# Keeping two of the seven blended MLP products in PSUM across all trips, with renumbered eviction counts

A Trainium2 kernel in raw Bass, reviewed for correctness before it was run.

## The reference

~~~python
import math
import jax, jax.numpy as jnp
from jax import lax
import numpy as np
D_MODEL = 2048
BATCH = 1
SEQ = 256
DEPTH = 2
N_EVEN = (DEPTH + 1) // 2
N_ODD = DEPTH // 2
HEAD_DIM = 128
FOX_HEADS = (D_MODEL // 2) // HEAD_DIM
RET_HEADS = (D_MODEL // 2) // HEAD_DIM
FOX_WIDTH = FOX_HEADS * HEAD_DIM
RET_WIDTH = RET_HEADS * HEAD_DIM
Q_BLOCK = 128
RET_CHUNK = 128
S5_WIDTH = D_MODEL // 2
S5_GROUP = 16
S5_GROUPS = S5_WIDTH // S5_GROUP
S5_STATE = 64
CONV_WIDTH = D_MODEL // 2
CONV_K = 3
MEM_LEN = 256
XA_HEADS = 4
XA_HEAD_DIM = 128
XA_WIDTH = XA_HEADS * XA_HEAD_DIM
D_FF = 4 * D_MODEL
EVEN_IN = 3 * FOX_WIDTH + FOX_HEADS + 4 * RET_WIDTH
ODD_IN = S5_WIDTH + 3 * CONV_WIDTH
MIX_OUT = FOX_WIDTH + RET_WIDTH
EPS = 1e-6
ROPE_BASE = 10000.0
kernel_name = 'hybrid_fox_retnet_s5_shortconv_trunk'
F32 = jnp.float32
def rmsnorm(x, g):
    xf = x.astype(F32)
    y = xf * lax.rsqrt(jnp.mean(xf * xf, axis=-1, keepdims=True) + EPS)
    return (y * g.astype(F32)).astype(x.dtype)
def to_heads(t, n_heads):
    b, l, _ = t.shape
    return t.reshape(b, l, n_heads, -1).transpose(0, 2, 1, 3)
def fox_attention(q, k, v, f_logit):
    b, h, l, d = q.shape
    nq = l // Q_BLOCK
    c = jnp.cumsum(jax.nn.log_sigmoid(f_logit.astype(F32)), axis=1).transpose(0, 2, 1)
    qb = q.reshape(b, h, nq, Q_BLOCK, d).transpose(2, 0, 1, 3, 4)
    cb = c.reshape(b, h, nq, Q_BLOCK).transpose(2, 0, 1, 3)
    kpos = jnp.arange(l)
    scale = d ** -0.5
    def block(args):
        qi, ci, i = args
        s = jnp.einsum('bhqd,bhkd->bhqk', qi, k, preferred_element_type=F32) * scale
        s = s + ci[..., None] - c[:, :, None, :]
        qpos = i * Q_BLOCK + jnp.arange(Q_BLOCK)
        s = jnp.where(qpos[:, None] >= kpos[None, :], s, -jnp.inf)
        p = jax.nn.softmax(s, axis=-1)
        return jnp.einsum('bhqk,bhkd->bhqd', p.astype(v.dtype), v)
    o = lax.map(block, (qb, cb, jnp.arange(nq)))
    return o.transpose(1, 0, 3, 2, 4).reshape(b, l, h * d)
def rotary(t):
    d = t.shape[-1]
    l = t.shape[2]
    half = d // 2
    inv = ROPE_BASE ** (-jnp.arange(half, dtype=F32) / half)
    ang = jnp.arange(l, dtype=F32)[:, None] * inv[None, :]
    cos, sin = jnp.cos(ang), jnp.sin(ang)
    t1 = t[..., :half].astype(F32)
    t2 = t[..., half:].astype(F32)
    return jnp.concatenate([t1 * cos - t2 * sin, t1 * sin + t2 * cos], axis=-1).astype(t.dtype)
def retention(q, k, v):
    b, h, l, d = q.shape
    cs = RET_CHUNK
    n = l // cs
    q = rotary(q)
    k = rotary(k) * (d ** -0.5)
    log_g = jnp.log1p(-jnp.exp2(-5.0 - jnp.arange(h, dtype=F32)))
    pos = jnp.arange(cs, dtype=F32)
    diff = pos[:, None] - pos[None, :]
    dmask = jnp.where(diff >= 0, jnp.exp(log_g[:, None, None] * jnp.maximum(diff, 0.0)), 0.0)
    zeta = jnp.exp(log_g[:, None] * (cs - 1 - pos)[None, :])
    xi = jnp.exp(log_g[:, None] * (pos + 1)[None, :])
    g_chunk = jnp.exp(log_g * cs)
    qc = q.reshape(b, h, n, cs, d)
    kc = k.reshape(b, h, n, cs, d)
    vc = v.reshape(b, h, n, cs, d)
    s = jnp.einsum('bhnid,bhnjd->bhnij', qc, kc, preferred_element_type=F32) * dmask[None, :, None]
    o_intra = jnp.einsum('bhnij,bhnje->bhnie', s, vc.astype(F32))
    kv = jnp.einsum('bhnjd,hj,bhnje->nbhde', kc.astype(F32), zeta, vc.astype(F32))
    def step(r, kv_n):
        return g_chunk[None, :, None, None] * r + kv_n, r
    _, r_prev = lax.scan(step, jnp.zeros_like(kv[0]), kv)
    o_cross = jnp.einsum('bhnid,nbhde->bhnie', qc.astype(F32), r_prev) * xi[None, :, None, :, None]
    o = (o_intra + o_cross).reshape(b, h, l, d)
    mu = jnp.mean(o, axis=-1, keepdims=True)
    var = jnp.mean(jnp.square(o - mu), axis=-1, keepdims=True)
    o = (o - mu) * lax.rsqrt(var + EPS)
    return o.transpose(0, 2, 1, 3).reshape(b, l, h * d)
def s5_mixer(u, a_re, a_im, b_re, b_im, c_re, c_im, d_skip, log_step, w_glu):
    bsz, l, _ = u.shape
    uf = u.astype(F32).reshape(bsz, l, S5_GROUPS, S5_GROUP)
    lam = lax.complex(jnp.minimum(a_re.astype(F32), -1e-4), a_im.astype(F32))
    step = jnp.exp(log_step.astype(F32))
    a_bar = jnp.exp(lam * step)
    b_bar = ((a_bar - 1.0) / lam)[..., None] * lax.complex(b_re.astype(F32), b_im.astype(F32))
    bu = jnp.einsum('blgc,gpc->blgp', uf.astype(jnp.complex64), b_bar)
    a_seq = jnp.broadcast_to(a_bar, (l,) + a_bar.shape)
    def combine(e1, e2):
        a1, b1 = e1
        a2, b2 = e2
        return a1 * a2, a2 * b1 + b2
    states = jax.vmap(lambda bu_b: lax.associative_scan(combine, (a_seq, bu_b), axis=0)[1])(bu)
    c_mat = lax.complex(c_re.astype(F32), c_im.astype(F32))
    y = jnp.einsum('blgp,gcp->blgc', states, c_mat).real + d_skip.astype(F32) * uf
    y = y.reshape(bsz, l, S5_WIDTH)
    g = jax.nn.gelu(y)
    return (g * jax.nn.sigmoid(g @ w_glu.astype(F32))).astype(u.dtype)
def short_conv_mixer(h, gate_b, gate_c, conv_w):
    z = gate_c * h
    rhs = conv_w[:, None, :].astype(z.dtype)
    y = lax.conv_general_dilated(z, rhs, window_strides=(1,), padding=[(CONV_K - 1, 0)],
                                 dimension_numbers=('NWC', 'WIO', 'NWC'),
                                 feature_group_count=z.shape[-1])
    return gate_b * y
def even_mixer(xn, w_in, b_forget, w_out):
    proj = xn @ w_in
    cuts = [FOX_WIDTH, 2 * FOX_WIDTH, 3 * FOX_WIDTH, 3 * FOX_WIDTH + FOX_HEADS,
            3 * FOX_WIDTH + FOX_HEADS + RET_WIDTH, 3 * FOX_WIDTH + FOX_HEADS + 2 * RET_WIDTH,
            3 * FOX_WIDTH + FOX_HEADS + 3 * RET_WIDTH]
    fq, fk, fv, ff, rq, rk, rv, rg = jnp.split(proj, cuts, axis=-1)
    fox = fox_attention(to_heads(fq, FOX_HEADS), to_heads(fk, FOX_HEADS), to_heads(fv, FOX_HEADS), ff + b_forget)
    ret = retention(to_heads(rq, RET_HEADS), to_heads(rk, RET_HEADS), to_heads(rv, RET_HEADS))
    ret = (jax.nn.silu(rg.astype(F32)) * ret).astype(xn.dtype)
    return jnp.concatenate([fox.astype(xn.dtype), ret], axis=-1) @ w_out
def odd_mixer(xn, w_in, a_re, a_im, b_re, b_im, c_re, c_im, d_skip, log_step, w_glu, conv_w, w_out):
    proj = xn @ w_in
    cuts = [S5_WIDTH, S5_WIDTH + CONV_WIDTH, S5_WIDTH + 2 * CONV_WIDTH]
    u, h, gb, gc = jnp.split(proj, cuts, axis=-1)
    ssm = s5_mixer(u, a_re, a_im, b_re, b_im, c_re, c_im, d_skip, log_step, w_glu)
    conv = short_conv_mixer(h, gb, gc, conv_w).astype(xn.dtype)
    return jnp.concatenate([ssm, conv], axis=-1) @ w_out
def cross_attention(xn, memn, wq, wkv, wo):
    b, l, _ = xn.shape
    m = memn.shape[1]
    q = (xn @ wq).reshape(b, l, XA_HEADS, XA_HEAD_DIM)
    k, v = jnp.split(memn @ wkv, 2, axis=-1)
    k = k.reshape(b, m, XA_HEADS, XA_HEAD_DIM)
    v = v.reshape(b, m, XA_HEADS, XA_HEAD_DIM)
    s = jnp.einsum('blhd,bmhd->bhlm', q, k, preferred_element_type=F32) * (XA_HEAD_DIM ** -0.5)
    p = jax.nn.softmax(s, axis=-1)
    o = jnp.einsum('bhlm,bmhd->blhd', p.astype(v.dtype), v).reshape(b, l, XA_WIDTH)
    return o @ wo
def sq_relu_mlp(xn, w1, w2):
    return jnp.square(jax.nn.relu(xn @ w1)) @ w2
def setup_inputs(seed: int = 0) -> dict:
    key = jax.random.key(seed)
    ks = jax.random.split(key, 32)
    def nrm(k, shape, scale):
        return jax.random.normal(k, shape, F32) * scale
    def gain(k, shape):
        return 1.0 + 0.05 * jax.random.normal(k, shape, F32)
    n_idx = jnp.arange(S5_STATE, dtype=F32)
    a_im0 = jnp.broadcast_to(math.pi * n_idx, (N_ODD, S5_GROUPS, S5_STATE))
    return {
        'x': nrm(ks[0], (BATCH, SEQ, D_MODEL), 1.0),
        'mem': nrm(ks[1], (BATCH, MEM_LEN, D_MODEL), 1.0),
        'norm_mix': gain(ks[2], (DEPTH, D_MODEL)),
        'norm_xattn': gain(ks[3], (DEPTH, D_MODEL)),
        'norm_mlp': gain(ks[4], (DEPTH, D_MODEL)),
        'norm_mem': gain(ks[5], (D_MODEL,)),
        'norm_final': gain(ks[6], (D_MODEL,)),
        'ab_w_in': nrm(ks[7], (N_EVEN, D_MODEL, EVEN_IN), D_MODEL ** -0.5),
        'ab_b_forget': 3.0 + 0.1 * jax.random.normal(ks[8], (N_EVEN, FOX_HEADS), F32),
        'ab_w_out': nrm(ks[9], (N_EVEN, MIX_OUT, D_MODEL), MIX_OUT ** -0.5),
        'cd_w_in': nrm(ks[10], (N_ODD, D_MODEL, ODD_IN), D_MODEL ** -0.5),
        's5_a_re': -0.5 + 0.01 * jax.random.normal(ks[11], (N_ODD, S5_GROUPS, S5_STATE), F32),
        's5_a_im': a_im0 + 0.01 * jax.random.normal(ks[12], (N_ODD, S5_GROUPS, S5_STATE), F32),
        's5_b_re': nrm(ks[13], (N_ODD, S5_GROUPS, S5_STATE, S5_GROUP), (2 * S5_GROUP) ** -0.5),
        's5_b_im': nrm(ks[14], (N_ODD, S5_GROUPS, S5_STATE, S5_GROUP), (2 * S5_GROUP) ** -0.5),
        's5_c_re': nrm(ks[15], (N_ODD, S5_GROUPS, S5_GROUP, S5_STATE), (2 * S5_STATE) ** -0.5),
        's5_c_im': nrm(ks[16], (N_ODD, S5_GROUPS, S5_GROUP, S5_STATE), (2 * S5_STATE) ** -0.5),
        's5_d': nrm(ks[17], (N_ODD, S5_GROUPS, S5_GROUP), 1.0),
        's5_log_step': jax.random.uniform(ks[18], (N_ODD, S5_GROUPS, S5_STATE), F32,
                                          minval=math.log(1e-3), maxval=math.log(1e-1)),
        's5_w_glu': nrm(ks[19], (N_ODD, S5_WIDTH, S5_WIDTH), S5_WIDTH ** -0.5),
        'conv_w': nrm(ks[20], (N_ODD, CONV_K, CONV_WIDTH), CONV_K ** -0.5),
        'cd_w_out': nrm(ks[21], (N_ODD, MIX_OUT, D_MODEL), MIX_OUT ** -0.5),
        'xa_wq': nrm(ks[22], (DEPTH, D_MODEL, XA_WIDTH), D_MODEL ** -0.5),
        'xa_wkv': nrm(ks[23], (DEPTH, D_MODEL, 2 * XA_WIDTH), D_MODEL ** -0.5),
        'xa_wo': nrm(ks[24], (DEPTH, XA_WIDTH, D_MODEL), XA_WIDTH ** -0.5),
        'mlp_w1': nrm(ks[25], (DEPTH, D_MODEL, D_FF), D_MODEL ** -0.5),
        'mlp_w2': nrm(ks[26], (DEPTH, D_FF, D_MODEL), D_FF ** -0.5),
    }
def reference(x, mem, norm_mix, norm_xattn, norm_mlp, norm_mem, norm_final,
              ab_w_in, ab_b_forget, ab_w_out, cd_w_in,
              s5_a_re, s5_a_im, s5_b_re, s5_b_im, s5_c_re, s5_c_im, s5_d, s5_log_step, s5_w_glu,
              conv_w, cd_w_out, xa_wq, xa_wkv, xa_wo, mlp_w1, mlp_w2):
    memn = rmsnorm(mem, norm_mem)
    h = x
    for layer in range(DEPTH):
        xn = rmsnorm(h, norm_mix[layer])
        if layer % 2 == 0:
            e = layer // 2
            mix = even_mixer(xn, ab_w_in[e], ab_b_forget[e], ab_w_out[e])
        else:
            o = layer // 2
            mix = odd_mixer(xn, cd_w_in[o], s5_a_re[o], s5_a_im[o], s5_b_re[o], s5_b_im[o],
                            s5_c_re[o], s5_c_im[o], s5_d[o], s5_log_step[o], s5_w_glu[o],
                            conv_w[o], cd_w_out[o])
        h = h + mix.astype(h.dtype)
        xa = cross_attention(rmsnorm(h, norm_xattn[layer]), memn, xa_wq[layer], xa_wkv[layer], xa_wo[layer])
        h = h + xa.astype(h.dtype)
        ff = sq_relu_mlp(rmsnorm(h, norm_mlp[layer]), mlp_w1[layer], mlp_w2[layer])
        h = h + ff.astype(h.dtype)
    return rmsnorm(h, norm_final)
_drawn_inputs = setup_inputs
def setup_inputs(seed=0):
    import zlib
    import numpy as np
    out = dict(_drawn_inputs(seed))
    spreads = {}
    factors = {'norm_xattn': 8.0,
     'norm_mem': 5.629,
     'ab_b_forget': 23.907,
     's5_a_re': 64.0,
     's5_a_im': 47.704,
     's5_b_re': 64.0,
     's5_b_im': 64.0,
     's5_c_re': 64.0,
     's5_c_im': 64.0,
     's5_log_step': 56.36}
    for name, (base, spread) in spreads.items():
        noise = np.random.default_rng([zlib.crc32(name.encode()), seed]).standard_normal(out[name].shape)
        drawn = base * np.exp(spread * noise) if base else spread * noise
        out[name] = __import__('jax').numpy.asarray(drawn.astype(out[name].dtype))
    for name, factor in factors.items():
        out[name] = (out[name] * factor).astype(out[name].dtype)
    return out
~~~

## The kernel before

This version passed the check below.

Parts that the change does not touch are left out, as marked.

~~~python
from contextlib import ExitStack
import concourse.bass as bass
import numpy as np
from concourse import mybir
F32 = mybir.dt.float32
F32R = mybir.dt.float32r
BF16 = mybir.dt.bfloat16
I32 = mybir.dt.int32
ACT = mybir.ActivationFunctionType
ALU = mybir.AluOpType
AX = mybir.AxisListType
P = 128
D = 2048
L = 256
TOK = L // P
NB = 512
BLOCKS = D // NB
FF = 4 * D
EPS = 1e-6
HD = 128
HALVES = 8
RING = 4
CHUNK = 1024
CHUNKS = FF // CHUNK
G, GC, ST = 64, 16, 64
Q = G // 2
T8 = 8
J = L // T8
GW = T8 * GC
NEG = -1.0e30
MIX, XAT, MLP, MEM = 0, 32, 64, 96
class Place:
    def __init__(self):
        self.n, self.reg, self.rates = {}, None, {}
    def at(self, what, plus=0, by=1):
        v = (self.n.get(what, 0) + plus) // by
        if self.reg is None or not self.rates.get(what):
            return v
        return self.reg * (self.rates[what] // by) + v
# ... lines 40 to 62 left out
Q_ORDER = [(0, 0), (1, 0), (2, 0), (0, 1), (1, 1), (2, 1), (3, 0), (3, 1)]
Q_DONE = [Q_ORDER.index((hh, 1)) + 1 for hh in range(4)]
UNIT_BLOCKS = {"full": 1, "wide": 1, "pair": 2, "seq": 2, "mixed": 4, "heads": 2, "query": 2}
STEP_RATES = {"half": 32, "unit": 4, "block": 8, "hid": 4}
S_BEHIND = {(0, 5): (("p6", 0),), (0, 7): (("p6", 1),),
            (1, 1): (("p5", 0), ("p5", 1)), (1, 3): (("p4", 0), ("p4", 1)),
            (1, 5): (("p7", 0), ("p7", 1)), (1, 7): (("p3", 0), ("p3", 1)),
            (2, 1): (("p1", 0),), (2, 3): (("p1", 1),), (2, 5): (("p2", 0),), (2, 7): (("p2", 1),)}
S_SLOT = {"p1": 0, "p5": 0, "p7": 1, "p2": 2, "p4": 2, "p6": 3, "p3": 3}
S_KT = {"p1": (0, 0), "p2": (4, 0), "p4": (4, 1), "p6": (8, 0), "p7": (8, 1), "p3": (12, 0), "p5": (12, 1)}
# ... lines 73 to 84 left out
PLACE_OF, CHUNK_HALVES = half_places()
FIRST_HALVES = 2 * HALVES + CHUNK_HALVES - PLACE_OF[2, 0]
def trunk(nc, x, mem, norm_final, ab_w_in, ab_b_forget,
# ... lines 88 to 90 left out
    with ctx:
        def sb(name, shape, dt=F32):
            return ctx.enter_context(nc.sbuf_tensor(name, shape, dt))
        def sem(name):
            return ctx.enter_context(nc.semaphore(name))
# ... lines 96 to 116 left out
        A_SIZE = 11200
# ... lines 118 to 168 left out
        YB, Y_FIRST = 4, 12
        CB = J // T8
        SCAN_STEPS = T8 - 1 + 2 * (CB - 1)
        UT0 = view(0, 2112, "p (r q j) -> p r q j", r=2, q=Q)
        UT = UT0[:, :, :, 1:J + 1]
        S = view(2112, 2048, "p (r j q) -> p r j q", r=2, q=Q)
# ... lines 175 to 201 left out
        acc = ctx.enter_context(nc.psum_tensor("acc", [P, 4, NB], F32))
        tp = ctx.enter_context(nc.psum_tensor("tp", [P, 2, NB], F32))
        at = ctx.enter_context(nc.psum_tensor("at", [P, 2, NB], F32))
        fp_d = nc.dram_tensor("fp_d", [T8, Q, 2, P], F32, kind="Internal").ap()
        et_d = nc.dram_tensor("et_d", [P, Q, 2, GW], F32, kind="Internal").ap()
        ca_d = nc.dram_tensor("ca_d", [2, P, Q, GW], F32, kind="Internal").ap()
        k_d = nc.dram_tensor("k_d", [GC, G, 240], F32, kind="Internal").ap()
        u_d = nc.dram_tensor("u_d", [2, Q * GC, L], F32, kind="Internal").ap()
        r_d = nc.dram_tensor("r_d", [1, L], F32, kind="Internal").ap()
        kv_d = nc.dram_tensor("kv_d", [2, P, 1024], F32, kind="Internal").ap()
        t_d = nc.dram_tensor("t_d", [P, G, GW], F32, kind="Internal").ap()
        c_d = nc.dram_tensor("c_d", [8, L], F32, kind="Internal").ap()
        y_d = nc.dram_tensor("y_d", [2, L, Q * GC], F32, kind="Internal").ap()
# ... lines 215 to 274 left out
        s_in = [sem(f"s_in{n}") for n in range(4)]
        t_sum, form_sum, form_hi, form_ready, s_free = (sem(n) for n in (
            "t_sum", "form_sum", "form_hi", "form_ready", "s_free"))
        par_of = {n: i for i, n in enumerate((
            "lre", "lim", "ls", "step", "k", "r", "e", "mag", "th", "ph", "sin", "cos",
            "t1", "t2", "t3", "t4"))}
        E_UNITS = [("rq", 0), ("rk", 0), ("rv", 0), ("rg", 0), ("rq", 1), ("rk", 1), ("rv", 1),
                   ("rg", 1), ("fq", 0), ("fk", 0), ("fv", 0), ("fq", 1), ("fk", 1), ("fv", 1)]
        FW = 1024
        E_COL = {"fq": 0, "fk": FW, "fv": 2 * FW, "rq": 3 * FW + 8, "rk": 4 * FW + 8,
                 "rv": 5 * FW + 8, "rg": 6 * FW + 8}
        O_UNITS = [("u", 0), ("u", 1), ("h", 0), ("gc", 0), ("gb", 0), ("h", 1), ("gc", 1), ("gb", 1)]
        O_KIND = ["wide", "heads"] + 6 * ["full"]
        O_COL = {"u": 0, "h": 1024, "gb": 2048, "gc": 3072}
        OUT_ORDER = (2, 3, 0, 1)
        TAB_CHUNKS = (3, 4, 5, 6)
        FACTOR_T, STORE_T = 4, 16
        DVE_T = [32 + 6 * k - 2 for k in range(16)]
        CHUNK_T = [32 + 6 * k + 1 for k in range(16)]
        SIN_T = 29
        X8_T, SCAN_T, Y_T = 25, 39, 53
        SWAP_T = (49, 51, 52)
        SCALE = float(HD) ** -0.5
# ... lines 298 to 303 left out
        OB = 4 + 14 + 4 + 2 + 4 + 8 * CHUNKS - 1
        BLEND_AT = HALVES * (4 + 14 + 4 + 2 + 4 * CHUNKS + 8 + 2 + 1 + 2 + 2)
        BLEND_END = BLEND_AT + FIRST_HALVES + (CHUNKS - 2) * CHUNK_HALVES + PLACE_OF[2, 0]
# ... lines 307 to 335 left out
        def _(sp):
            p = Place()
            p.n = {"half": 0, "unit": 0}
            def slab(i, src, first=False):
                if not first:
                    sp.wait_ge(lo_ready, p.at("half", 2 * i + 2 - 8))
                sp.dma_start(raw[:, i], src.rearrange("(k p) n -> p k n", p=P)).then_inc(raw_landed[i], 16)
            def load(kind, w, cols, order=(0, 1, 2, 3), row0=0, first=False, hook=None, freed=None):
                for i in range(RING):
                    if freed is not None:
                        sp.wait_ge(lo_ready, p.at("half", freed[i]))
                        first = True
# ... lines 348 to 354 left out
                    if kind == "heads":
                        if not first:
                            sp.wait_ge(lo_ready, p.at("half", 2 * i + 2 - 8))
                        sp.dma_start(raw[:, i].rearrange("p a (b n) -> p (a b) n", b=2),
# ... lines 359 to 365 left out
                    if kind == "mixed" and i < 2:
                        if not first:
                            sp.wait_ge(lo_ready, p.at("half", 2 * i + 2 - 8))
                        for b in range(2):
# ... lines 370 to 501 left out
            def mlp_blend():
# ... lines 503 to 507 left out
                def own_loads(row0, again):
                    def hook(i):
                        if i == 0:
                            if again is None:
                                sp.wait_ge(half_used, BLEND_AT)
                            else:
                                sp.wait_ge(lo_ready, p.at("half", PLACE_OF["p5", 1] + 1))
                            s_load(0, row0, 0)
                        if i == 1:
                            if again is not None:
                                sp.wait_ge(t_sum, p.at("s", 1) * 8)
                                s_load(3, again + NB, 1)
                                sp.wait_ge(lo_ready, p.at("half", PLACE_OF["p4", 1] + 1))
                            s_load(2, row0 + NB, 0)
                        if i == 2:
                            if again is not None:
                                sp.wait_ge(lo_ready, p.at("half", PLACE_OF["p7", 1] + 1))
                            s_load(1, row0, 1)
                        if i == 3:
                            if again is not None:
                                sp.wait_ge(lo_ready, p.at("half", PLACE_OF["p3", 1] + 1))
                            s_load(3, row0 + NB, 1)
                    return hook
# ... lines 531 to 561 left out
        def _(pe):
# ... lines 563 to 565 left out
            def first_unit(src, tok, after):
                hi, lo = src
                for i, (blk, kt0, opens, closes) in enumerate(plan("full")):
                    w = i % RING
                    parts = [(acc[:, 2 * blk + t, :], kk, slice(t * P, (t + 1) * P))
# ... lines 571 to 573 left out
                    for a, kk, c in parts:
                        pe.matmul(a, hi[:, kt0 + kk, c], whi[:, w, kk], start=opens and kk == 0, stop=False)
                    for kk in range(2):
                        wait_tp_read(pe, tok.pop(kt0 + kk))
# ... lines 578 to 587 left out
            def unit(kind, src, tok, after=None, order=(0, 1, 2, 3), kbase=0):
                hi, lo = src
                for i, (blk, kt0, opens, closes) in enumerate(plan(kind, order, kbase)):
                    par = (p.n["block"] + blk) % 2
                    if opens and p.n["block"] + blk >= 2:
                        pe.wait_ge(acc_free[par], p.at("block", blk, by=2))
                    pe.wait_ge(lo_ready, p.at("half", i + 1))
                    w = (p.n["half"] + i) % RING
                    for kk in range(2):
                        if kt0 + kk in tok:
                            wait_tp_read(pe, tok.pop(kt0 + kk))
                        for t in range(TOK):
                            a = acc[:, 2 * par + t, :]
                            xh, xl = (s[:, kt0 + kk, t * P:(t + 1) * P] for s in (hi, lo))
                            pe.matmul(a, xh, whi[:, w, kk], start=opens and kk == 0, stop=False)
                            pe.matmul(a, xh, wlo[:, w, kk], start=False, stop=False)
                            last = pe.matmul(a, xl, whi[:, w, kk], start=False, stop=closes and kk == 1)
# ... lines 605 to 610 left out
            def final_pair(tok):
                hi, lo = yt
                steps = plan("pair")
                def half(i, t):
                    blk, kt0, opens, closes = steps[i]
                    par = (p.n["block"] + blk) % 2
                    for kk in range(2):
                        a = acc[:, 2 * par + t, :]
                        xh, xl = (s[:, kt0 + kk, t * P:(t + 1) * P] for s in (hi, lo))
                        w = (p.n["half"] + i) % RING
                        pe.matmul(a, xh, whi[:, w, kk], start=opens and kk == 0, stop=False)
                        pe.matmul(a, xh, wlo[:, w, kk], start=False, stop=False)
                        last = pe.matmul(a, xl, whi[:, w, kk], start=False, stop=closes and kk == 1)
# ... lines 624 to 650 left out
            def transpose_block(src, tok=None, kt0=0):
                tokens = []
                for b in range(2):
# ... lines 654 to 659 left out
                    tokens.append(token)
                    if tok is not None:
                        tok[kt0 + 2 * b] = tok[kt0 + 2 * b + 1] = token
                return tokens
# ... lines 664 to 924 left out
            def wide_unit(tok, after):
                n0, par_ = p.n["at"], p.n["block"] % 2
                banks = [at[:, (n0 + d) % 2, :] for d in range(2)] + [acc[:, 2 * par_ + d, :] for d in range(2)]
                for i in range(HALVES):
# ... lines 929 to 933 left out
                    for hh, o in enumerate(banks):
# ... lines 935 to 939 left out
                        narrow_first = i > 0 and hh % 2 == 1
                        for narrow in (narrow_first, not narrow_first):
                            closes = i == 7 and narrow != narrow_first
                            for kk in range(2):
# ... lines 944 to 958 left out
            def hidden_unit(tok, after, paired=True):
# ... lines 960 to 977 left out
                def narrow(i):
                    pe.wait_ge(lo_ready, p.at("half", i + 1))
                    for kk in range(8):
                        last = pe.matmul(head(i)[:, 0:L], split_weights(wlo, "heads", i)[:, kk, :],
                                         x2[:, 0, 8 * (i // 4) + kk, :],
                                         start=False, stop=i >= 4 and not narrow_first(i) and kk == 7)
                    return last
                for i in range(0, HALVES, 2):
# ... lines 986 to 1062 left out
                pe.wait_ge(t_in[b], 16 * (k // 4 + 1))
                bank = open_at()
                assert p.n["at"] == at_before_y + k
                parts = [(q, s, bank[J * (2 * q + s):J * (2 * q + s + 1), 0:GW]) for q in range(2) for s in range(2)]
                for q, s, o in parts:
                    mm(o, S[:, s, :, 2 * k + q], CAb[b][:, s, q, :], True, False)
                for q, s, o in parts:
                    last = mm(o, UT[:, s, 2 * k + q, :], Tc[b][:, s, q, :], False, True)
                close_at(last)
            def s5_steps(t):
                if 0 <= t - X8_T - 2 < 8 and (t - X8_T) % 2:
                    s5_x(t - X8_T - 3)
                    s5_x(t - X8_T - 2)
                if 0 <= t - Y_T < 16 and (t - Y_T) % 2 == 0:
                    s5_y(t - Y_T)
                    s5_y(t - Y_T + 1)
            def conv_steps(o, i):
                prev = O_UNITS[o - 1] if 0 < o <= 8 else None
                if prev and prev[0] == "gc" and i == 2:
                    wait_freed(pe, p, 1)
                    transpose_block(hn)
                if prev and prev[0] == "gb" and i == 1:
                    wait_freed(pe, p, 1)
                    transpose_block(onat, y_tok, 8 + 4 * prev[1])
            def odd_after(o, i):
                if o == 0:
                    after_pairs(i)
                conv_steps(o, i)
                s5_steps(8 * o + i)
            wide_unit(x_tok, lambda i: odd_after(0, i))
            hidden_unit(x_tok, lambda i: odd_after(1, i))
            for o in range(2, 8):
                unit("full", xt, x_tok, lambda i, o=o: odd_after(o, i))
            def conv_out(i):
                odd_after(9, i)
                if i in (4, 5):
                    b = i - 4
                    pe.wait_ge(ge_ready, b + 1)
                    transpose_block(yy[:, :, b * NB:(b + 1) * NB], x_tok, 4 * b)
            def gated(b):
                pe.wait_ge(ssm_ready, b + 1)
                transpose_block(sg[:, :, b * NB:(b + 1) * NB], y_tok, 4 * b)
            unit("pair", yt, y_tok, lambda i: odd_after(8, i), kbase=8)
            unit("pair", yt, y_tok, conv_out, kbase=8)
            unit("seq", xt, x_tok, lambda i: gated(0) if i == 6 else None)
            unit("pair", yt, y_tok, lambda i: gated(1) if i == 1 else None)
            def last_out(i):
                if i == 0:
                    h_block(0, 2)
                if i == 2:
                    h_block(1, 1)
            unit("pair", yt, y_tok, last_out)
            attention_and_out(1, lambda i: h_block(2 + i, 2 - i) if i < 2 else None)
            s_banks = {"p1": at[:, 0, :], "p6": at[:, 0, :], "p7": at[:, 0, :], "p5": at[:, 1, :], "p3": at[:, 1, :],
                       "p2": tp[:, 0, :], "p4": tp[:, 1, :]}
            def s_half(name, j, first=False):
                kt, t = S_KT[name]
                o, w = s_banks[name], p.n["half"] % RING
                if j == 0:
                    if name == "p1" and not first:
                        pe.wait_ge(s_free, p.at("s") * 7 - 1)
                    elif name == "p6":
                        pe.wait_ge(form_ready, p.at("s") * 2 + 1)
                        pe.wait_ge(s_free, p.at("s") * 7 + 1)
                    elif name == "p5":
                        pe.wait_ge(form_ready, p.at("s") * 2 + 2)
                    elif name == "p7":
                        pe.wait_ge(s_free, p.at("s") * 7 + 3)
                    elif name == "p3":
                        pe.wait_ge(s_free, p.at("s") * 7 + 4)
                pe.wait_ge(lo_ready, p.at("half", 1))
                opens, joins = name in ("p1", "p2", "p4", "p5"), name in ("p6", "p7", "p3")
                for kk in range(2):
                    xh, xl = (v[:, kt + 2 * j + kk, t * P:(t + 1) * P] for v in yt)
                    pe.matmul(o, xh, whi[:, w, kk], start=opens and j == 0 and kk == 0, stop=False,
                              skip_group_check=joins)
                    pe.matmul(o, xh, wlo[:, w, kk], start=False, stop=False, skip_group_check=joins)
                    last = pe.matmul(o, xl, whi[:, w, kk], start=False, stop=j == 1 and kk == 1,
                                     skip_group_check=joins)
                last.then_inc(half_used, 1)
                p.bump("half")
            def hidden_blend(u):
                b0 = p.n["block"]
                def head(i):
                    return acc[:, 2 * ((b0 + i % 4 // 2) % 2) + i % 2, :]
                def wide(i):
                    if i in (0, 2):
                        pe.wait_ge(acc_free[(b0 + i // 2) % 2], p.at("block", i // 2, by=2))
                    pe.wait_ge(hi_ready, p.at("half", i % 2 + 1))
                    for kk in range(8):
                        last = pe.matmul(head(i).rearrange("p (a n) -> p a n", a=2),
                                         split_weights(whi, "heads", p.n["half"] + i % 2)[:, kk, :],
                                         x2[:, :, 8 * (i // 4) + kk, :],
                                         start=i < 4 and kk == 0, stop=i >= 6 and kk == 7)
                    return last
                def narrow(i):
                    pe.wait_ge(lo_ready, p.at("half", i % 2 + 1))
                    for kk in range(8):
                        last = pe.matmul(head(i)[:, 0:L], split_weights(wlo, "heads", p.n["half"] + i % 2)[:, kk, :],
                                         x2[:, 0, 8 * (i // 4) + kk, :], start=False, stop=i in (4, 5) and kk == 7)
                    return last
                for i in range(0, HALVES, 2):
                    one, two = (narrow, wide) if i == 6 else (wide, narrow)
                    one(i)
                    one(i + 1)
                    two(i).then_inc(half_used, 1)
                    two(i + 1).then_inc(half_used, 1)
                    p.bump("half", 2)
                    for name, j in behind(u, i + 1):
                        s_half(name, j)
                p.bump("unit")
                p.bump("block", 2)
            def pair_blend(tok, first=False):
                for i, (blk, kt0, opens, closes) in enumerate(plan("pair")):
                    par, w = (p.n["block"] + blk) % 2, p.n["half"] % RING
                    if opens:
                        pe.wait_ge(acc_free[par], p.at("block", blk, by=2))
                    pe.wait_ge(lo_ready, p.at("half", 1))
                    for kk in range(2):
                        if kt0 + kk in tok:
                            wait_tp_read(pe, tok.pop(kt0 + kk))
                        for t in range(TOK):
                            a = acc[:, 2 * par + t, :]
                            xh, xl = (v[:, kt0 + kk, t * P:(t + 1) * P] for v in yt)
                            pe.matmul(a, xh, whi[:, w, kk], start=opens and kk == 0, stop=False)
                            pe.matmul(a, xh, wlo[:, w, kk], start=False, stop=False)
                            last = pe.matmul(a, xl, whi[:, w, kk], start=False, stop=closes and kk == 1)
                    last.then_inc(half_used, 1)
                    p.bump("half")
                    for name, j in behind(2, i):
                        s_half(name, j, first)
                p.bump("unit")
# ... lines 1195 to 1220 left out
        def _(act):
# ... lines 1222 to 1229 left out
            def split(i, kind):
                if p.n["unit"] == 0 and i in (0, 2):
                    act.wait_ge(raw_second if i else raw_first, 16)
                elif i % 2 == 0 or (p.n["unit"] == 0 and i in (1, 3)):
                    loads = p.bump(f"slab{i // 2}", 2 if kind == "query" or kind == "mixed" and i < 4 else 1)
                    act.wait_ge(raw_landed[i // 2], loads * 16)
                if p.n["half"] + i >= RING or p.reg is not None:
                    act.wait_ge(half_used, p.at("half", i - RING + 1))
                act.activation(split_weights(whi, kind, p.n["half"] + i), half_weights(raw, kind, i), ACT.Copy)\
# ... lines 1239 to 1315 left out
            def s5_tables(t):
                if t - 4 == FACTOR_T:
                    at_copy(lambda bank: [(fput, bank)])
                if t - 4 not in CHUNK_T:
                    return
                k = CHUNK_T.index(t - 4)
# ... lines 1322 to 1701 left out
            def s_split(name, j):
                n = S_SLOT[name]
                if j == 0 and name in ("p1", "p2"):
                    act.wait_ge(s_in[n], p.at("s", 1) * 16)
                elif j == 0 and name == "p3":
                    act.wait_ge(s_in[n], p.at("s", 1) * 32)
                elif name == "p6":
                    act.wait_ge(t_sum, p.at("s") * 8 + 4 + 2 * j)
                elif name == "p4":
                    act.wait_ge(t_sum, p.at("s") * 8 + 7 + j)
                act.wait_ge(half_used, p.at("half", 1 - RING))
# ... lines 1713 to 1783 left out
        def _(dve):
# ... lines 1785 to 1864 left out
            def re_tables(t):
# ... lines 1866 to 1874 left out
                part = [(k, t - t0) for k, t0 in enumerate(DVE_T) if 0 <= t - t0 < 4]
                if not part:
                    return
                (k, part), = part
# ... lines 1879 to 2369 left out
                    lo_parts(yt, 4)
            unit("pair", gate_slots)
            def last_slots(i):
                if i == 1:
                    add_block(0, 2, -2)
                if i == 3:
                    add_block(1, 1, 0)
                if i in (4, 6):
                    lo_parts(xt, 0 if i == 4 else 4, XAT + 16)
            unit("pair", last_slots)
            def xq1_first(i):
                if i in (1, 2):
                    add_block(1 + i, 3 - i, -2 if i == 1 else 0)
                if i in (2, 3):
                    lo_parts(xt, 8 + 4 * (i - 2), XAT + 16)
                if i == 5:
                    mean_square(5)
                if i == 6:
                    rms(5, root_count(5))
            p.bump("at", 8 + 16)
            attention_and_out(1, xq1_first, 5, MLP + 16)
            used = {}
            n_wide = p.n["at"]
            p.bump("at", 2)
            def bank_halves(bank):
                return bank.rearrange("p (a n) -> p n a", a=2)
            def wide_sums():
                for hh in range(2):
                    n = n_wide + hh
                    dve.wait_ge(at_full, n + 1)
                    dve.tensor_reduce(hid[:, hh, :], bank_halves(at[:, n % 2, :]), AX.X, ALU.add)\
                       .then_inc(at_free[n % 2], 1)
                for hh in (2, 3):
                    dve.wait_ge(*((wide_done, 3) if hh == 2 else (half_used, p.at("half"))))
                    ins = dve.tensor_reduce(hid[:, hh, :], bank_halves(acc[:, 2 * parity(p, 1) + hh % 2, :]),
                                            AX.X, ALU.add)
                ins.then_inc(acc_free[parity(p, 1)], 1)
            def head_sum(u, hh):
                dve.wait_ge(half_used, p.at("half", used[u - 1, 4 + hh] - p.n["half"]))
                par_ = parity(p, 2 - hh // 2)
                ins = dve.tensor_reduce((hid, hid2)[u - 1][:, hh, :], bank_halves(acc[:, 2 * par_ + hh % 2, :]),
                                        AX.X, ALU.add)
                if hh % 2:
                    ins.then_inc(acc_free[par_], 1)
            def head_lo(u, j):
                dve.wait_ge(hid_sq, p.at("hid", 1))
                k = 4 * (u - 1) + 2 * j
                dve.tensor_tensor(yt[1][:, k:k + 2, :], (hid, hid2)[u - 1][:, 2 * j:2 * j + 2, :],
                                  yt[0][:, k:k + 2, :].bitcast(F32), ALU.subtract).then_inc(hid_ready, 1)
                p.bump("hid")
            def s_lo(name, j):
                dve.wait_ge(hi_ready, p.at("half", 1))
                w = p.n["half"] % RING
                dve.tensor_tensor(wlo[:, w], sraw[S_SLOT[name]][:, 2 * j:2 * j + 2, :], whi[:, w].bitcast(F32),
                                  ALU.subtract).then_inc(lo_ready, 1)
                p.bump("half")
                used[name, j] = p.n["half"]
            def evict(nth, name, bank, into):
                dve.wait_ge(half_used, p.at("half", used[name, 1] - p.n["half"]))
                if nth is not None:
                    dve.wait_ge(s_free, p.at("s") * 7 + nth)
                for t, n in into:
                    hb = h[:, t, n * NB:(n + 1) * NB]
                    last = dve.scalar_tensor_tensor(out=hb, in0=bank, scalar=rstd[:, 14 if n == 2 else 15, t:t + 1],
                                                    in1=hb, op0=ALU.mult, op1=ALU.add)
                last.then_inc(s_free, 1)
            def raw_sum(o, a, j, landed=None, after=None, split=None):
                if landed is not None:
                    dve.wait_ge(*landed)
                if after is not None:
                    dve.wait_ge(t_sum, p.at("s") * 8 + after)
                if split is not None:
                    dve.wait_ge(lo_ready, p.at("half", used[split, j] - p.n["half"]))
                o, a = (sraw[n][:, 2 * j:2 * j + 2, :] for n in (o, a))
                dve.tensor_tensor(o, o, a, ALU.add).then_inc(t_sum, 1)
            def form_lo(n):
                dve.wait_ge(form_hi, p.at("s") * 2 + n + 1)
                k = 8 + 4 * n
                dve.tensor_tensor(yt[1][:, k:k + 4, :], (hid, hid2)[n][:, :, :], yt[0][:, k:k + 4, :].bitcast(F32),
                                  ALU.subtract).then_inc(form_ready, 1)
            a11, a21 = hid[:, :, 0:P], hid[:, :, P:L]
            a12, a22 = hid2[:, :, 0:P], hid2[:, :, P:L]
            formed = {}
            def mark(ins):
                steps[0] += 1
                ins.then_inc(dve_step, 1)
                p.bump("step")
                return p.n["step"]
            def marked(v):
                dve.wait_ge(dve_step, p.at("step", v - p.n["step"]))
            def plain_lo(u, i):
                kind = "pair" if u == 2 else "heads"
                dve.wait_ge(hi_ready, p.at("half", 1))
                n = p.n["half"]
                dve.tensor_tensor(split_weights(wlo, kind, n), half_weights(raw, kind, i),
                                  split_weights(whi, kind, n).bitcast(F32), ALU.subtract).then_inc(lo_ready, 1)
                p.bump("half")
                used[u, i] = p.n["half"]
            def up_first():
                plain_lo(0, 0)
                add_block(0, 2, used[2, 5] - p.n["half"], 14)
                marked(formed["s2"])
                dve.scalar_tensor_tensor(out=a12, in0=a12, scalar=-1.0, in1=a11, op0=ALU.mult,
                                         op1=ALU.subtract).then_inc(form_sum, 1)
                plain_lo(0, 1)
                add_block(1, 1, used[2, 7] - p.n["half"], 14)
                raw_sum(0, 1, 1, split="p1")
                plain_lo(0, 2)
                raw_sum(1, 3, 0, (s_in[3], p.at("s") * 32 + 16), after=1)
                raw_sum(3, 0, 0, after=3)
                plain_lo(0, 3)
                form_lo(0)
                plain_lo(0, 4)
                raw_sum(1, 3, 1, after=2)
                plain_lo(0, 5)
                raw_sum(3, 0, 1, after=5)
                s_lo("p6", 0)
                evict(1, "p2", tp[:, 0, :], ((0, 2),))
                plain_lo(0, 6)
                plain_lo(0, 7)
                s_lo("p6", 1)
                p.bump("unit")
                p.bump("block", 2)
            def up_second():
                plain_lo(1, 0)
                dve.wait_ge(form_ready, p.at("s") * 2 + 1)
                head_sum(1, 0)
                head_sum(1, 1)
                plain_lo(1, 1)
                head_sum(1, 2)
                head_sum(1, 3)
                form_lo(1)
                s_lo("p5", 0)
                s_lo("p5", 1)
                raw_sum(2, 3, 0, after=4, split="p2")
                plain_lo(1, 2)
                evict(2, "p6", at[:, 0, :], ((0, 3),))
                plain_lo(1, 3)
                head_lo(1, 0)
                raw_sum(2, 3, 1, after=6, split="p2")
                s_lo("p4", 0)
                s_lo("p4", 1)
                plain_lo(1, 4)
                plain_lo(1, 5)
                head_lo(1, 1)
                evict(3, "p5", at[:, 1, :], ((1, 3),))
                s_lo("p7", 0)
                s_lo("p7", 1)
                plain_lo(1, 6)
                evict(4, "p4", tp[:, 1, :], ((1, 2),))
                plain_lo(1, 7)
                s_lo("p3", 0)
                s_lo("p3", 1)
                p.bump("unit")
                p.bump("block", 2)
            def down(first=False, final=False):
                plain_lo(2, 0)
                if not first:
                    dve.wait_ge(form_ready, p.at("s") * 2)
                head_sum(2, 0)
                head_sum(2, 1)
                plain_lo(2, 1)
                head_sum(2, 2)
                head_sum(2, 3)
                if not final:
                    s_lo("p1", 0)
                if not first:
                    evict(-2, "p7", at[:, 0, :], ((1, 2), (1, 3)))
                plain_lo(2, 2)
                plain_lo(2, 3)
                head_lo(2, 0)
                if not final:
                    s_lo("p1", 1)
                if not first:
                    evict(-1, "p3", at[:, 1, :], ((0, 3),))
                plain_lo(2, 4)
                plain_lo(2, 5)
                head_lo(2, 1)
                if not final:
                    s_lo("p2", 0)
                plain_lo(2, 6)
                if not final:
                    dve.wait_ge(hid_ready, p.at("hid"))
                    formed["s1"] = mark(dve.tensor_tensor(a22, a22, a21, ALU.subtract))
                    marked(formed["s1"])
                    formed["s3"] = mark(dve.tensor_tensor(a21, a11, a21, ALU.subtract))
                plain_lo(2, 7)
                if not final:
                    evict(None if first else 0, "p1", at[:, 0, :], ((0, 2),))
                    marked(formed["s3"])
                    formed["s2"] = mark(dve.scalar_tensor_tensor(out=a11, in0=a11, scalar=-1.0, in1=a22,
                                                                 op0=ALU.mult, op1=ALU.subtract))
                    s_lo("p2", 1)
                    raw_sum(0, 1, 0, (s_in[1], p.at("s", 1) * 16), split="p1")
                p.bump("unit")
                p.bump("block", 2)
            def wide_slots(i):
                if i == 1:
                    lo_parts(xt, 4, MLP + 16)
                pair_slots(i, MLP + 16)
                if i == 6:
                    mean_square(6)
                if i == 7:
                    rms(6, root_count(6))
                    dve.wait_ge(rstd_ready, 7)
                    link(dve.tensor_tensor(rstd[:, 14, :], rstd[:, 6, :], rstd[:, 6, :], ALU.mult))
                    link(dve.tensor_scalar(rstd[:, 15, :], rstd[:, 14, :], -1.0, None, ALU.mult))
            def first_heads(i):
                if i == 1:
                    wide_sums()
                if i in (3, 5):
                    head_lo(1, i // 2 - 1)
            def last_pair(i):
                if i == 1:
                    add_block(0, 2, -2, 14)
                if i == 2:
                    add_block(1, 1, 0, 14)
            unit("wide", wide_slots)
            unit("heads", first_heads)
            used.update({(1, i): p.n["half"] - HALVES + i + 1 for i in range(HALVES)})
            p.n["s"], p.n["step"] = 0, steps[0]
            down(first=True)
            for _ in range(CHUNKS - 2):
                up_first()
                up_second()
                p.bump("s")
                down()
            up_first()
            up_second()
            down(final=True)
            unit("pair", last_pair)
            dve.wait_ge(cst["gf"], 16)
            for t in range(TOK):
                for n in (2, 3):
                    dve.wait_ge(*((half_used, p.at("half", 2 * n - 6)) if t else (tail_done, n - 1)))
                    par_ = parity(p, 4 - n)
# ... lines 2606 to 2618 left out
        def _(pool):
# ... lines 2620 to 2637 left out
            def load_decay(g, hh):
                n = at_before_ret + 4 * g + hh - 2
                if g or hh >= 2:
                    pool.wait_ge(at_free[n % 2], n // 2 + 1)
                pool.dma_start(dec[:, hh % 2, :], decay_in[:, 4 * g + hh, :]).then_inc(dec_in[hh % 2], 16)
# ... lines 2643 to 2703 left out
            T = {n: par[:, i, :] for n, i in par_of.items()}
            X = [ptmp[:, i, :] for i in range(16)]
# ... lines 2706 to 2858 left out
_INS = ["x", "mem", "norm_final", "ab_w_in", "ab_b_forget",
# ... lines 2860 to 2883 left out
def kernel(**inputs):
# ... lines 2885 to 2892 left out
    for name, a in given.items():
        arrays[f"in_{name}"] = a
        args.append(nc.dram_tensor(f"in_{name}", a.shape, mybir.dt.from_np(a.dtype), kind="ExternalInput").ap())
    args.append(nc.dram_tensor("out_0", (1, L, D), F32, kind="ExternalOutput").ap())
# ... lines 2897 to 2900 left out
~~~

## The change

In the second layer's MLP, seven products per trip feed output blocks 2 and 3 of `h`. The products `p2` and `p4` each have a `tp` bank to themselves and always go to the same block with the same scale. The change lets them accumulate in PSUM over all trips and evicts each once, in the last `down`, instead of on every trip. Evictions per trip fall from seven to five, so the `s_free` counts on PE and DVE are renumbered, and VectorE is relieved of two PSUM passes per trip.

~~~diff
--- before.py
+++ after.py
@@ -1119,20 +1119,21 @@
                 kt, t = S_KT[name]
                 o, w = s_banks[name], p.n["half"] % RING
                 if j == 0:
                     if name == "p1" and not first:
-                        pe.wait_ge(s_free, p.at("s") * 7 - 1)
+                        pe.wait_ge(s_free, p.at("s") * 5 - 1)
                     elif name == "p6":
                         pe.wait_ge(form_ready, p.at("s") * 2 + 1)
-                        pe.wait_ge(s_free, p.at("s") * 7 + 1)
+                        pe.wait_ge(s_free, p.at("s") * 5 + 1)
                     elif name == "p5":
                         pe.wait_ge(form_ready, p.at("s") * 2 + 2)
                     elif name == "p7":
-                        pe.wait_ge(s_free, p.at("s") * 7 + 3)
+                        pe.wait_ge(s_free, p.at("s") * 5 + 2)
                     elif name == "p3":
-                        pe.wait_ge(s_free, p.at("s") * 7 + 4)
+                        pe.wait_ge(s_free, p.at("s") * 5 + 3)
                 pe.wait_ge(lo_ready, p.at("half", 1))
-                opens, joins = name in ("p1", "p2", "p4", "p5"), name in ("p6", "p7", "p3")
+                kept = name in ("p2", "p4") and p.at("s") > 0
+                opens, joins = name in ("p1", "p2", "p4", "p5") and not kept, name in ("p6", "p7", "p3") or kept
                 for kk in range(2):
                     xh, xl = (v[:, kt + 2 * j + kk, t * P:(t + 1) * P] for v in yt)
                     pe.matmul(o, xh, whi[:, w, kk], start=opens and j == 0 and kk == 0, stop=False,
                               skip_group_check=joins)
@@ -2426,9 +2427,9 @@
                 used[name, j] = p.n["half"]
             def evict(nth, name, bank, into):
                 dve.wait_ge(half_used, p.at("half", used[name, 1] - p.n["half"]))
                 if nth is not None:
-                    dve.wait_ge(s_free, p.at("s") * 7 + nth)
+                    dve.wait_ge(s_free, p.at("s") * 5 + nth)
                 for t, n in into:
                     hb = h[:, t, n * NB:(n + 1) * NB]
                     last = dve.scalar_tensor_tensor(out=hb, in0=bank, scalar=rstd[:, 14 if n == 2 else 15, t:t + 1],
                                                     in1=hb, op0=ALU.mult, op1=ALU.add)
@@ -2483,9 +2484,8 @@
                 raw_sum(1, 3, 1, after=2)
                 plain_lo(0, 5)
                 raw_sum(3, 0, 1, after=5)
                 s_lo("p6", 0)
-                evict(1, "p2", tp[:, 0, :], ((0, 2),))
                 plain_lo(0, 6)
                 plain_lo(0, 7)
                 s_lo("p6", 1)
                 p.bump("unit")
@@ -2502,22 +2502,21 @@
                 s_lo("p5", 0)
                 s_lo("p5", 1)
                 raw_sum(2, 3, 0, after=4, split="p2")
                 plain_lo(1, 2)
-                evict(2, "p6", at[:, 0, :], ((0, 3),))
+                evict(1, "p6", at[:, 0, :], ((0, 3),))
                 plain_lo(1, 3)
                 head_lo(1, 0)
                 raw_sum(2, 3, 1, after=6, split="p2")
                 s_lo("p4", 0)
                 s_lo("p4", 1)
                 plain_lo(1, 4)
                 plain_lo(1, 5)
                 head_lo(1, 1)
-                evict(3, "p5", at[:, 1, :], ((1, 3),))
+                evict(2, "p5", at[:, 1, :], ((1, 3),))
                 s_lo("p7", 0)
                 s_lo("p7", 1)
                 plain_lo(1, 6)
-                evict(4, "p4", tp[:, 1, :], ((1, 2),))
                 plain_lo(1, 7)
                 s_lo("p3", 0)
                 s_lo("p3", 1)
                 p.bump("unit")
@@ -2541,8 +2540,11 @@
                 if not final:
                     s_lo("p1", 1)
                 if not first:
                     evict(-1, "p3", at[:, 1, :], ((0, 3),))
+                if final:
+                    evict(0, "p2", tp[:, 0, :], ((0, 2),))
+                    evict(1, "p4", tp[:, 1, :], ((1, 2),))
                 plain_lo(2, 4)
                 plain_lo(2, 5)
                 head_lo(2, 1)
                 if not final:
~~~

## The check

The check is the build for the chip, then a run in the instruction-level simulator with its race detector on. The run must end, and the outputs must be finite and agree with the reference within bounds. The ways it can end:

A. it passes
B. a data race: two accesses to the same memory (SBUF, PSUM or DRAM) that nothing orders, a PSUM bank conflict among them
C. a semaphore race: a wait that different increments can meet, or an increment or clear that is not ordered with a wait and can change what the wait sees
D. deadlock or hang: instructions wait on each other for ever, whether the build finds the cycle, the simulator stops, or the run times out
E. NaN or inf turns up in an output or on the way
F. wrong values: finite, but they differ from the reference by more than the check allows
G. a read of memory that was never written or still holds another tile's data, or an access out of bounds
H. the build refuses the kernel: no space, an operand or instruction that the hardware rules do not allow, or a check of the builder such as low-precision accumulation
I. the chip stops the program with an error

## The review, before the run

**Accumulation in `tp`.**
- `kept` is false at s = 0, so the first `p2` and `p4` start their groups.
- From s = 1, `start=False` with `skip_group_check` adds to the bank, as `p6`, `p7` and `p3` already do. The Trainium skill's PSUM page says a matmul without the first flag adds where the written bit is set.
- In the visible code nothing else in the blend uses `tp`, so no other start clears those bits.
- `p2` and `p4` both use `rstd[:, 14]`, so the deferred sum is the same up to rounding.

**Renumbered counts.** Evictions per trip are now p1, p6, p5, p7, p3.
- `p6` waits for 5s+1, which is p1 evicted. `p7` waits for 5s+2, which is p6 evicted. `p3` waits for 5s+3, which is p5 evicted.
- The next `p1` waits for 5s−1 with the new s, which is p7 evicted.
- `p5` reopens `at[:, 1]` behind p6's wait, which covers the earlier p3 eviction.
- No count exceeds the available increments, so there is no deadlock.

**Coverage lost with the removed evictions.** `head_lo(2, ·)` overwrites `yt` tiles 4 to 7, which `p2` and `p4` read. `head_sum(2, ·)` waits on `half_used` for unit 1 halves 4 to 7, which come after `p4`. `evict("p7")` also waits for a half that comes after `p4`. This is safe.

**PSUM reads at the end.** Both new evictions wait on `half_used` for `used[name, 1]`, the last half of that product. PE is then on `acc`, so there is no bank conflict.

**Final `down`, the least trusted place.** The loop calls `p.bump("s")` before each `down()`. After the loop come `up_first()`, `up_second()` and `down(final=True)` with no bump, so s is 6 there and not 7. Real `s_free` values and waits are:
- After p1, p6 and p5 of s = 6, the count is 33.
- `evict(-2, "p7", ...)` waits for 28. It updates `h` (1,2) and (1,3) and makes the count 34.
- `evict(-1, "p3", ...)` waits for 29, updates (0,3), and makes it 35.
- `evict(0, "p2", ...)` waits for 30 and updates (0,2).
- `evict(1, "p4", ...)` waits for 31 and reads and writes (1,2).

The p4 eviction reads the block that p7 has just written, and needs at least 34. Its wait for 31 was met before p7 was issued.

Other waits between the two do not help:
- `plain_lo(2, 2)` and `plain_lo(2, 3)` wait on `hi_ready`, which depends on p3's halves being used.
- `head_lo(2, 0)` waits on `hid_sq`, which follows a `head_sum` issued before p7's eviction.
- The `half_used` waits for p3, p2 and p4 concern halves whose low parts were written before that eviction.

None implies that p7's write has finished. The p2 eviction is safe, because p1's write of (0,2) is covered through PE's p6 wait.

The old final `down` had the same low waits. There, p7's write of (1,2) followed p4's eviction in `up_second`, and `head_sum(2, 3)` waited on PE using half (1,7). That half's low part came after p4's eviction on VectorE, so the order held by another path. The change reverses the two and loses that path.

**Does same-engine order suffice?** The Trainium skill's VectorE page says the drain does not make a same-engine read after write safe. It also reports that one intervening op cured the measured case, and six ops lie between here, so real stale data is unlikely. The kernel still guards same-engine hazards several instructions apart, with `marked(formed["s3"])` and `raw_sum(..., after=4)`, which suggests that the detector wants a semaphore path. Wrong values are then less likely than a report of unordered accesses to `h[:, 1, 1024:1536]`.

Shapes, dtypes and space are unchanged. Hidden code could hold another `s_free` wait, but nothing shown suggests it.

Chances: A 0.16, B 0.74, C 0.01, D 0.02, E 0.01, F 0.03, G 0.01, H 0.02, I 0.00.

Forecast: B

## The result

The version failed with a data race.

~~~text
RaceCondition: Single-core race (core 0)
READ(h) without proper synchronization with prior op WRITE(h) which is DVE instruction #1987, but this READ is only synchronized with DVE instructions through #1983.
Prior Instruction I-21819 : DVE TensorScalarPtr wait:S[s_free]>=28 out=[dt.float32@h_set+3072:[[4096, 128], [1, 512]]] in=[dt.float32@at_set:[[1024, 128], [1, 512]], dt.float32@rstd_set+29:[[32, 128], [1, 1]], dt.float32@h_set+3072:[[4096, 128], [1, 512]]] op0=AluOpType.mult reverse0=False op1=AluOpType.add reverse1=False apply_transpose=False is_tensor_scalar_addr=False is_scalar_tensor_tensor=True is_tensor_tensor_scan=False negate_second_output=False 
Current Instruction I-21835 : DVE TensorScalarPtr wait:S[s_free]>=31 out=[dt.float32@h_set+3072:[[4096, 128], [1, 512]]] in=[dt.float32@tp_set+512:[[1024, 128], [1, 512]], dt.float32@rstd_set+29:[[32, 128], [1, 1]], dt.float32@h_set+3072:[[4096, 128], [1, 512]]] op0=AluOpType.mult reverse0=False op1=AluOpType.add reverse1=False apply_transpose=False is_tensor_scalar_addr=False is_scalar_tensor_tensor=True is_tensor_tensor_scan=False negate_second_output=False  update:S[s_free]++1
~~~

## The repair

A later version passed the same check. Against the failing version:

~~~diff
--- before.py
+++ after.py
@@ -2592,18 +2592,19 @@
             p.n["s"], p.n["step"] = 0, steps[0]
             down(first=True)
             for _ in range(CHUNKS - 2):
                 up_first()
                 up_second()
                 p.bump("s")
                 down()
             up_first()
             up_second()
+            p.bump("s")
             down(final=True)
             unit("pair", last_pair)
             dve.wait_ge(cst["gf"], 16)
             for t in range(TOK):
                 for n in (2, 3):
                     dve.wait_ge(*((half_used, p.at("half", 2 * n - 6)) if t else (tail_done, n - 1)))
                     par_ = parity(p, 4 - n)
                     hb = h[:, t, n * NB:(n + 1) * NB]
                     dve.scalar_tensor_tensor(out=hb, in0=acc[:, 2 * par_ + t, :], scalar=rstd[:, 14, t:t + 1], in1=hb,
~~~

## Why

**The fault.** `down` expects `s` to have been advanced already for the next trip. Its calls `evict(-2, "p7", ...)` and `evict(-1, "p3", ...)` use negative offsets from that new base, and inside the loop `p.bump("s")` stands before `down()`. After the loop the code runs `up_first()`, `up_second()` and `down(final=True)` with no bump between them. `CHUNKS` is 8, so the loop bumps six times, and the final `down` is built with s = 6 instead of 7.

**The arithmetic.** The first `down` evicts p1, which makes `s_free` 1. Each of the six loop trips adds five (p6, p5, p7, p3, p1), which makes 31. The last `up_second` evicts p6 and p5, which makes 33. The final `down` then does the following:

| eviction | wait at s = 6 | count after it |
|---|---|---|
| p7: (1,2), (1,3) | 28 | 34 |
| p3: (0,3) | 29 | 35 |
| p2: (0,2) | 30 | 36 |
| p4: (1,2) | 31 | 37 |

The tool prints exactly the waits for p7 and p4: `S[s_free]>=28` on the prior instruction and `S[s_free]>=31` on the current one. Both name `h_set+3072`, which is t = 1 at row offset 2048 plus n = 2 at 1024, the block (1,2). The current instruction reads `tp_set+512`, the bank of p4.

So p4's eviction adds to a block that p7's eviction wrote shortly before. Its wait for 31 was met by the p1 eviction at the end of the last loop trip. A wait covering p7 needs at least 34. The other waits between the two cover earlier DVE work only, hence "only synchronized with DVE instructions through #1983", while the write is #1987.

**Why it showed only now.** The missing bump was in the passing version too. There the last p4 eviction was the 47th increment. The final p7 eviction should have waited for 7·7−2 = 47 and waited for 40. In that version p4's eviction of (1,2) preceded p7's and sat in `up_second`. `head_sum(2, 3)` then waited for the last half of unit 1 on PE, and the low part of that half is written on VectorE after the p4 eviction. That path fits the pass, although no run isolates it. The change put p4's eviction after p7's, with only the stale `s_free` count to guard it.

**The repair.** The single added line `p.bump("s")` makes s = 7. The four waits become 33, 34, 35 and 36. Each is the increment of the eviction directly before it, so p4 cannot start before p7's write is complete. All four counts come from instructions earlier in the same queue, so no wait is unreachable. This cures the ordering and does not merely silence the check.

The same line also raises `dve.wait_ge(form_ready, p.at("s") * 2)` from 12 to 14, the total that seven pairs of `form_lo` give. The reported race has nothing to do with that wait.

Giving p4 an offset of 4 instead of 1 would make its wait 34 and cover this pair without the bump (not run).

**Not settled.** The message does not say which source line is #1983. The later version passed, so nothing else in the changed accumulation in `tp` tripped the check.

## On a chip

Harm on the chip is possible but not shown. The Trainium skill's page on VectorE says that program order and the drain do not make a same-engine read after write safe, but it also reports that one intervening VectorE operation removed the staleness it measured. The code puts six VectorE operations between p7's write and p4's read, so stale data is unlikely, and no run here tests it.

## The review in hindsight

The review named the cause and chose the right letter. The deciding step was to replay the final `down` with real numbers: "The loop calls `p.bump("s")` before each `down()`", so "s is 6 there and not 7". It then set the available `s_free` counts beside the waits, and found that p4 "needs at least 34" and waited for 31. The tool's 28 and 31 are the values it computed.

It also ruled out the other waits between the two evictions, and explained why the same low waits had passed before, when p4 came before p7. It correctly cleared p2, whose earlier write of (0,2) is ordered through PE's p6 wait. Its note that stale data was less likely than a report of unordered accesses fits the result. No real flaw is visible.

## What to carry to other kernels

When an operation moves from a loop body to the peeled last pass, recompute every wait there with the counter values of that pass, including whether the trip counter is bumped as it is in the loop. A wait that is too low can stay hidden as long as another path orders the same pair, and moving one of the two can remove that path. Two VectorE updates of the same block still need a wait or an explicit drain that covers the first update's completion; program order alone did not satisfy the race detector here.
